# A change to a kernel

A Trainium2 kernel in Tile. Each change is traced through the code before it is run; then its result is given, and at the end why.

## The inputs

From the reference program:

~~~python
D_MODEL = 1024
BATCH = 1
SEQ = 1024
DEPTH = 2
DEC_BATCH = 8
DEC_SEQ = 4
PAST_LEN = 8192
PAGE_SIZE = 128
D_MIX = D_MODEL
D_POOL = D_MIX // 4
D_CONV = D_MIX // 4
D_MLA = D_MIX - D_POOL - D_CONV
POOL_WINDOWS = (2, 4, 8, 16)
POOL_GROUPS = len(POOL_WINDOWS)
POOL_GW = D_POOL // POOL_GROUPS
POOL_MAX = max(POOL_WINDOWS)
CONV_W = 3
N_HEADS = 4
V_DIM = D_MLA // N_HEADS
NOPE = 64
ROPE = 32
Q_LORA = 256
KV_LORA = 128
ROPE_THETA = 10000.0
QBLK = 128
EPS = 1e-6
NEG = -1e30
SM_SCALE = 1.0 / math.sqrt(NOPE + ROPE)
COL_WIDTHS = (D_POOL, D_POOL, D_CONV, D_CONV, D_CONV, D_CONV, Q_LORA, KV_LORA, ROPE, D_MLA)
D_IN = sum(COL_WIDTHS)
kernel_name = "hybrid_pool_conv_mla_decoder_step"
~~~

The reference program's inputs, by name, type and shape:

~~~text
x_prompt: float32 [1, 1024, 1024]
x_sample: float32 [8, 4, 1024]
cache_latent: float32 [2, 640, 128, 128]
cache_krope: float32 [2, 640, 128, 32]
state_pool: float32 [2, 8, 15, 256]
state_conv: float32 [2, 8, 2, 256]
page_table: int32 [8, 64]
c_prompt: float32 [1, 1024]
c_sample: float32 [8, 1024]
norm_g: float32 [2, 1024]
w_ada: float32 [2, 1024, 3072]
b_ada: float32 [2, 3072]
w_in: float32 [2, 1024, 2464]
pool_w: float32 [2, 4, 64, 64]
pool_scale: float32 [2, 256]
conv_w: float32 [2, 3, 256]
q_norm_g: float32 [2, 256]
w_uq: float32 [2, 256, 384]
qn_g: float32 [2, 64]
qr_g: float32 [2, 32]
kv_norm_g: float32 [2, 128]
kr_g: float32 [2, 32]
w_uk: float32 [2, 128, 256]
kn_g: float32 [2, 64]
w_uv: float32 [2, 128, 512]
w_out: float32 [2, 1024, 1024]
~~~

## The kernel

This version passes the check below. Parts that the changes do not touch are left out, as marked.

~~~python
import math
from contextlib import ExitStack
import numpy as np
import concourse.bass as bass
import concourse.tile as tile
from concourse import mybir
F32 = mybir.dt.float32
F32R = mybir.dt.float32r
BF16 = mybir.dt.bfloat16
I32 = mybir.dt.int32
AF = mybir.ActivationFunctionType
ALU = mybir.AluOpType
AX = mybir.AxisListType
PSUM = bass.MemoryType.PSUM
# ... lines 15 to 17 left out
DEPTH = 2
NB = 8
NT = 4
NS = NB * NT
TOK = NS + SEQ
# ... lines 23 to 25 left out
NPOOL = 640
NH = 4
NOPE = 64
ROPE = 32
HD = NOPE + ROPE
# ... lines 31 to 34 left out
QW = 416
# ... lines 36 to 39 left out
KPC = 272
ADA = [o + 2 * c + i for c in range(4) for o in (8, 0) for i in range(2)] + list(range(16, 24))
def _build(nc, tc, a, ctx):
    v, s, g, te = nc.vector, nc.scalar, nc.gpsimd, nc.tensor
    s.preload_act_table_set("natural_log_exp_and_others")
    cp = ctx.enter_context(tc.tile_pool(name="cp", bufs=1))
# ... lines 46 to 53 left out
    def banks(stage):
        psum.close()
        pools.append((psum.enter_context(tc.tile_pool(name=f"pp{len(pools)}", bufs=1, space=PSUM, reuse_waits="tile")),
                      {"cache": 3, "main": 2}[stage]))
    def ps2(name):
        pp, n = pools[-1]
        return pp.tile([128, 2, 512], F32, tag="kp", name=name, bufs=n)
    def ps1(name):
        return pools[-1][0].tile([128, 512], F32, tag="tr", name=name, bufs=2)
    def psr(name):
        return pools[-1][0].tile([128, 512], F32, tag="rp", name=name)
    def psm(name):
        return pools[-1][0].tile([128, 512], F32, tag="mi", name=name)
    def f(ap):
        return ap.bitcast(F32)
    class Carve:
        def __init__(self, t):
            self.t, self.o = t.rearrange("p a b -> p (a b)"), 0
        def tile(self, shape, *_, **__):
            n = int(np.prod(shape[1:]))
            x = self.t[0:shape[0], self.o:self.o + n]
            self.o += n
            if len(shape) == 3:
                x = x.rearrange("p (a b) -> p a b", a=shape[1])
            elif len(shape) == 4:
                x = x.rearrange("p (a b c) -> p a b c", a=shape[1], b=shape[2])
            return x
    def act(out, in_, func, **k):
        s.activation(out, in_, func, **k)
    def tt(out, x, y, op, e=None):
        (e or v).tensor_tensor(out, x, y, op)
    def mul(out, x, y, e=None):
        tt(out, x, y, ALU.mult, e)
    def add(out, x, y, e=None):
        tt(out, x, y, ALU.add, e)
    def sub(out, x, y, e=None):
        tt(out, x, y, ALU.subtract, e)
    def split(h, lo, src, e=None):
        s.copy(h, src)
        sub(lo, src, f(h), e)
    banks("main")
    cpk = cp.tile([128, sum(CPK.values())], F32, name="cpk")
    vec = cp.tile([128, 42 * DEPTH], F32, name="vec")
    tmp = slot("consts").rearrange("p a b -> p (a b)")[:, 0:sum(CPT.values())]
    nc.sync.dma_start(tmp, a["cpt"])
    part = {}
    for t, widths in ((cpk, CPK), (tmp, CPT)):
        o = 0
        for n, w in widths.items():
            part[n] = t[:, o:o + w]
            o += w
    cT = cp.tile([128, 8, 32], F32, name="cTt")
    v.memset(cT, 0.0)
    v.tensor_copy(cT[:, :, 0:9], part["cT"].rearrange("p (k r) -> p k r", k=8))
    nmask, selb = part["nmask"], part["selb"]
    rep16, bmask, pq4 = part["rep16"][0:16], part["bmask"], part["pq4"]
    vecs = [vec[:, 42 * l:42 * l + 42] for l in range(DEPTH)]
    ropet = part["ropet"].rearrange("p (m c) -> p m c", m=9)
    rcnt = part["rcnt"].rearrange("p (i c) -> p i c", i=2)
    epsT = cp.tile([128, 1], F32, name="epsT")
    v.memset(epsT, EPS)
    ones = cp.tile([128, 128], F32, name="ones")
    v.memset(ones, 1.0)
    negs = cp.tile([128, 128], F32, name="negs")
    v.memset(negs, -1.0)
    ident = cp.tile([128, 128], F32, name="ident")
    v.tensor_copy(ident, part["ident"])
    bmask16 = cp.tile([128, 2, 128], BF16, name="bmask16")
    v.tensor_copy(bmask16[:, 0], ident)
# ... lines 123 to 130 stand in the diff
    v.memset(poolw, 0.0)
    mod = [cp.tile([128, 24, 9], F32, name=f"mod{l}") for l in range(DEPTH)]
    us = cp.tile([128, 2, NB, 19], F32, name="us")
    vs = cp.tile([128, 2, NB, 6], F32, name="vs")
    def turn_f(out, in_):
        te.transpose(out, in_, ident)
    def rstd(out, ms, inv_n, tmp, e=None):
        e = e or v
        t0, t1 = tmp
        act(t0, ms, AF.Ln, scale=inv_n, bias=epsT)
        act(t0, t0, AF.Exp, scale=-0.5)
        mul(out, t0, t0, e)
        v.tensor_scalar(t1, ms, -0.5 * inv_n, -0.5 * EPS, ALU.mult, ALU.add)
        mul(out, out, t1, e)
        v.scalar_tensor_tensor(out, out, 1.5, t0, ALU.add, ALU.mult)
    def pieces(pa, pb):
        return ((pa[:, :, 0:CH], lambda d: d[:, 0:2 * CH].rearrange("p (a b) -> p a b", a=2)),
                (pb[:, 0:CH], lambda d: d[:, 2 * CH:TOK]))
    background = []
    def tick():
        if background and next(background[0], background) is background:
            background.clear()
    def proj(wts, xc, name):
        ps = [(ps2(name + "a"), ps1(name + "b")) for _ in wts]
        for k in range(8):
            hi, lo = xc(k)
            for wt, (pa, pb) in zip(wts, ps):
                outs = (pa[:, 0, 0:CH], pa[:, 1, 0:CH], pb[:, 0:CH])
                for n in range(3):
                    te.matmul(outs[n], wt[:, 0, k, :], hi[:, n * CH:(n + 1) * CH], start=(k == 0), stop=False)
                for n in range(3):
                    te.matmul(outs[n], wt[:, 0, k, :], lo[:, n * CH:(n + 1) * CH], start=False, stop=False)
                for n in range(3):
                    te.matmul(outs[n], wt[:, 1, k, :], hi[:, n * CH:(n + 1) * CH], start=False, stop=(k == 7))
            tick()
        return [pieces(*x) for x in ps]
    def proj_chunk(o, wt, xc, c, ks=range(8)):
        for k in ks:
            hi, lo = xc(k)
            mm3(o, wt[:, 0, k, :], wt[:, 1, k, :], hi[:, c], lo[:, c], k == 0, k == 7)
    def proj1(wt, xc, name):
        return proj([wt], xc, name)[0]
    def mm3(out, lh, ll, rh, rl, start=True, stop=True):
        te.matmul(out, lh, rh, start=start, stop=False)
        te.matmul(out, lh, rl, start=False, stop=False)
        te.matmul(out, ll, rh, start=False, stop=stop)
    with tc.tile_pool(name="sc", bufs=1, reuse_waits="tile") as pool:
        e = pool.tile([128, 8, 32], F32, name="siluc")
        act(e, cT, AF.Exp, scale=-1.0)
        v.tensor_scalar_add(e, e, 1.0)
        v.reciprocal(e, e)
        mul(cT, cT, e)
# ... lines 183 to 187 left out
    def ada_mm(w, ps, ks):
        for k in ks:
            j = k % 4
            te.matmul(ps[32 * j:32 * j + 32, :], cT[:, k, :], w[:, k, :], start=(k < 4), stop=(k >= 4))
    def ada_end(l, n, mg, pt):
        for c in range(4):
            turn_f(pt[:, c * 128:(c + 1) * 128], mg[:, c * 128:(c + 1) * 128])
        m = mod[l][:, 4 * n:4 * n + 4, :]
        v.tensor_reduce(m, pt.rearrange("p (c j r) -> p c r j", c=4, j=4)[:, :, 0:9, :], AX.X, ALU.add)
        bc = lambda c0, w: vecs[l][:, c0:c0 + w].unsqueeze(2).to_broadcast([128, w, 9])
# ... lines 198 to 203 left out
    def ada_copy(ps, pool, e=None):
        mg = pool.tile([128, TOK], F32, tag="un", name="adamg", bufs=4)[:, 0:512]
        if e is None:
            s.copy(mg, ps)
        else:
            e.tensor_copy(mg, ps)
        return mg
    class P:
        pass
    def load_gains(l):
        r = P()
        t = cp.tile([128, 192], F32, tag="rows", name="rows")
        nc.sync.dma_start(t, a["rows"][l].to_broadcast([128, 192]))
        v.tensor_scalar_mul(t[:, 0:32], t[:, 0:32], SM)
        r.qr, r.kr, r.kv = t[:, 0:32], t[:, 32:64], t[:, 64:192]
        r.g = cp.tile([128, 1], F32, tag="gcol", name="gcol")
        v.memset(r.g, 1.0)
        gk = part["gqk"][0:NOPE, 2 * l:2 * l + 2]
        v.scalar_tensor_tensor(r.g[0:NOPE], gk[:, 0:1], SM, gk[:, 1:2], ALU.mult, ALU.mult)
        r.g3 = cp.tile([128, 3], F32, tag="gcol3", name="gcol3")
        g3 = part["gqk3"][:, 6 * l:6 * l + 6]
        v.scalar_tensor_tensor(r.g3, g3[:, 0:3], SM, g3[:, 3:6], ALU.mult, ALU.mult)
        add(r.g3, r.g3, part["isrope"])
        return r
    def load_small_w(l, r, wp, pool):
        w = pool.tile([128, 8, 128], F32, tag="wraw", name="wsmall", bufs=2).rearrange("p a b -> p (a b)")
        wq = w[:, 0:768].rearrange("p (c n) -> p c n", c=2)
        nc.sync.dma_start(wq, a["w_uq"][l])
        nc.sync.dma_start(w[:, 768:1024], a["w_uk"][l])
        for c in range(2):
# ... lines 234 to 242 stand in the diff
        split(r.wuv[:, 0], r.wuv[:, 1], w)
    def mla_norm(l, r, raw, pool):
        n = 9
        ms = pool.tile([128, n, 3], F32, tag="nms", name="nms")
        rs = pool.tile([128, n, 3], F32, tag="nrs", name="nrs")
        ta = pool.tile([128, n, 3], F32, tag="nta", name="nta")
        tb = pool.tile([128, n, 3], F32, tag="ntb", name="ntb")
        for m in range(0, n, 2):
            w = min(2, n - m)
            sq = pool.tile([128, TOK], F32, tag="un", name="nsq", bufs=4)[:, 0:w * QW].rearrange("p (n c) -> p n c", n=w)
            act(sq, raw[:, m:m + w, :], AF.Square)
            for i, (c0, c1) in enumerate(((0, 256), (256, 384), (384, 416))):
                v.tensor_reduce(ms[:, m:m + w, i:i + 1], sq[:, :, c0:c1], AX.X, ALU.add)
        for i, w in enumerate((256, 128, 32)):
            v.tensor_scalar_mul(ms[:, :, i], ms[:, :, i], 1.0 / w)
        rstd(rs, ms, 1.0, (ta, tb))
        ckv, kr = raw[:, :, 256:384], raw[:, :, 384:416]
        for m in range(n):
            for x, i, gain in ((ckv, 1, r.kv), (kr, 2, r.kr)):
                v.scalar_tensor_tensor(x[:, m], x[:, m], rs[:, m, i:i + 1], gain, ALU.mult, ALU.mult)
        t = pool.tile([128, TOK], F32, tag="un", name="nkr", bufs=4)[:, 0:n * ROPE].rearrange("p (n c) -> p n c", n=n)
        mul(t[:, :, 0:16], kr[:, :, 16:32], ropet[:, :, 32:48])
        mul(t[:, :, 16:32], kr[:, :, 0:16], ropet[:, :, 48:64])
        mul(kr, kr, ropet[:, :, 0:32])
        add(kr, kr, t)
        nc.sync.dma_start(a["newlat"][l, 0:NS, :], ckv[0:NS, 0, :])
        nc.sync.dma_start(a["newkr"][l, 0:NS, :], kr[0:NS, 0, :])
        nc.sync.dma_start(a["newlat"][l, NS:TOK, :].rearrange("(m p) c -> p m c", p=128), ckv[:, 1:9])
        nc.sync.dma_start(a["newkr"][l, NS:TOK, :].rearrange("(m p) c -> p m c", p=128), kr[:, 1:9])
        return rs[:, :, 0:1]
    def mla_turn(raw, m, cT_):
        pc = psr("mlat")
        for c in range(3):
            turn_f(pc[:, c * 128:(c + 1) * 128], raw[:, m, c * 128:(c + 1) * 128])
        split(cT_[:, 0], cT_[:, 1], pc[:, 0:384], v)
    def mla_tile(l, r, raw, rc, m, pool, qk, cT_, nxt, vout=None):
        q, k = qk
        mul(k[:, :, NOPE:HD], raw[:, m, 384:416].unsqueeze(1).to_broadcast([128, NH, ROPE]),
            ones[:, 0:32].unsqueeze(1).to_broadcast([128, NH, ROPE]), g)
        pq = psm("qps")
        for c in range(2):
            sl = slice(c * 128, (c + 1) * 128)
            mm3(pq[:, 0:384], cT_[:, 0, sl], cT_[:, 1, sl], r.wuq[:, 0, c], r.wuq[:, 1, c], c == 0, c == 1)
        pqv = pq[:, 0:384].rearrange("p (h d) -> p h d", h=NH)
        rq = rc[:, m, :]
        act(q, pqv, AF.Copy, scale=rq)
        sq = pool.tile([128, NH, HD], F32, tag="qsq", name="qsq")
        act(sq, pqv, AF.Square, scale=rq)
        ms = pool.tile([128, 3, NH], F32, tag="qms", name="qms")
        v.tensor_reduce(ms[:, 0, :].unsqueeze(2), sq[:, :, 0:NOPE], AX.X, ALU.add)
        v.tensor_reduce(ms[:, 2, :].unsqueeze(2), sq[:, :, NOPE:HD], AX.X, ALU.add)
# ... lines 294 to 300 stand in the diff
        act(sk, pkv, AF.Square)
        if vout is not None:
            yield
            yield
            pv = psm("vps")
            mm3(pv, cT_[:, 0, sl], cT_[:, 1, sl], r.wuv[:, 0], r.wuv[:, 1])
            s.copy(vout, pv)
        rs = pool.tile([128, 3, NH], F32, tag="qrs", name="qrs")
        ta = pool.tile([128, 3, NH], F32, tag="qta", name="qta")
        tb = pool.tile([128, 3, NH], F32, tag="qtb", name="qtb")
        v.tensor_reduce(ms[:, 1, :].unsqueeze(2), sk, AX.X, ALU.add)
        v.tensor_scalar_mul(ms[:, 2, :], ms[:, 2, :], NOPE / ROPE)
        rstd(rs, ms, 1.0 / NOPE, (ta, tb))
        bc = lambda i, w: rs[:, i, :].unsqueeze(2).to_broadcast([128, NH, w])
        mul(q[:, :, 0:NOPE], q[:, :, 0:NOPE], bc(0, NOPE))
        mul(k[:, :, 0:NOPE], k[:, :, 0:NOPE], bc(1, NOPE))
        x = q[:, :, NOPE:HD]
        mul(x, x, bc(2, ROPE))
        mul(x, x, r.qr.unsqueeze(1).to_broadcast([128, NH, ROPE]))
        b = lambda c0, c1: ropet[:, m, c0:c1].unsqueeze(1).to_broadcast([128, NH, c1 - c0])
        t = sk[:, :, 0:ROPE]
        mul(t[:, :, 0:16], x[:, :, 16:32], b(32, 48))
        mul(t[:, :, 16:32], x[:, :, 0:16], b(48, 64))
        mul(x, x, b(0, 32))
# ... lines 325 to 327 left out
        if nxt is not None:
            mla_turn(raw, nxt, cT_)
# ... lines 330 to 333 left out
    def prompt_prep(l, r, raw, rc, pool):
        qk = qk_tiles(r, pool)
        cT_ = r.wp.tile([128, 2, 384])
        for m in range(8):
            V = pool.tile([128, 512], F32, tag="Vm", name="Vm")
            yield from mla_tile(l, r, raw, rc, m + 1, pool, qk, cT_, m + 2 if m < 7 else None, V)
# ... lines 340 to 343 left out
            for i in range(2):
                pt = (psr, psm)[i]("qkTp")
                for c in range(3):
                    turn_f(pt[:, c * 128:(c + 1) * 128], qk[i].rearrange("p h d -> p (h d)")[:, c * 128:(c + 1) * 128])
                if i:
                    s.copy(o[:, i].rearrange("p c t -> p (c t)"), pt[:, 0:384])
                else:
                    for c in range(3):
                        act(o[:, i, c], pt[:, c * 128:(c + 1) * 128], AF.Copy, scale=r.g3[:, c:c + 1])
# ... lines 353 to 355 left out
    S = P()
    S.R = cp.tile([128, 132], F32, name="Rnew")
    S.mn = cp.tile([128, 1], F32, name="mnew")
    def sample_prep(l, r, raw, rc, pool):
        qk = qk_tiles(r, pool)
        cT_ = r.wp.tile([128, 2, 384])
# ... lines 362 to 366 left out
        mla_turn(raw, 0, cT_)
        yield
        yield
        yield from mla_tile(l, r, raw, rc, 0, pool, qk, cT_, 1)
# ... lines 371 to 373 left out
        for i in range(2):
            pt = (psr, psm)[i]("sqkt")
# ... lines 376 to 383 left out
        pq = psm("qaps")
        for h in range(NH):
            te.matmul(pq[:, h * NS:(h + 1) * NS], wT[:, h, :], qkT[0:NOPE, 0, h, :], start=True, stop=True)
        S.qa = cp.tile([128, NB, NH, NT], F32, tag="qa", name="qa")
        v.tensor_copy(S.qa, pq[:, 0:128].rearrange("p (h b t) -> p b h t", h=NH, b=NB))
        rp = pool.tile([128, TOK], F32, tag="un", name="rp", bufs=4)[:, 0:512].rearrange("p (h j d) -> p h j d", h=NH, j=4)
        v.tensor_copy(rp, qk[0][:, :, NOPE:HD].unsqueeze(2).to_broadcast([128, NH, 4, ROPE]))
        pt = psr("qrt")
        for h in range(NH):
            turn_f(pt[:, h * 128:(h + 1) * 128], rp[:, h].rearrange("p j d -> p (j d)"))
        for j in range(4):
            q = slice(32 * j, 32 * j + 32)
            for h in range(NH):
                v.tensor_copy(BD[q, :, 16 * j + 4 * h:16 * j + 4 * h + 4],
                              pt[q, h * 128:h * 128 + NS].rearrange("p (b t) -> p b t", b=NB))
        pn = psm("newsc")
        for h in range(NH):
            te.matmul(pn[32 * h:32 * h + 32, 0:NS], qkT[:, 0, h, :], qkT[:, 1, h, :], start=True, stop=True)
        yield
        sn = pool.tile([128, NS], F32, tag="sn", name="sn")
        add(sn, pn[:, 0:NS], nmask)
        v.tensor_reduce(S.mn, sn, AX.X, ALU.max)
        nb = pool.tile([128, 1], F32, tag="snb", name="snb")
        v.tensor_scalar_mul(nb, S.mn, -1.0)
        act(sn, sn, AF.Exp, bias=nb, accum_out=S.R[:, 128:129])
        pt = psr("pnT")
        turn_f(pt[0:NS, 0:128], sn)
        pT = pool.tile([128, TOK], F32, tag="un", name="pT", bufs=4)[0:NS, 0:128]
        v.tensor_copy(pT, pt[0:NS, 0:128])
        pr = psm("Rn")
        te.matmul(pr[:, 0:128], pT, raw[0:NS, 0, 256:384], start=True, stop=True)
        v.tensor_copy(S.R[:, 0:128], pr[:, 0:128])
        yield
    NU = 2 * NB
    NSTEP = 8
    def sample_attn(l, keep, pool, warm):
# ... lines 420 to 426 stand in the diff
            off = bass.IndirectOffsetOnAxis(ap=idx[l][:, u:u + 1], axis=0)
            g.indirect_dma_start(out=dst, out_offset=None, in_=a[src], in_offset=off)
        def gather_c(u):
            if u < NU:
                h = H[u] = P()
                h.b = u // 2
                h.latc = flat(slot(f"latc{l}_{u}"), 4096)
                rows(u, h.latc, "latc")
        def gather_n(u):
            h = H[u]
            h.lat = flat(slot(f"lat{l}_{u}"), 4096)
            rows(u, h.lat, "lat")
        def gather_kr(u):
# ... lines 440 to 538 stand in the diff
        def ada_step(u, q):
            c, odd = divmod(u, 2)
            if c >= len(ada):
                return
            if not odd:
                if q == 3:
                    A.w = ada_load(*ada[c])
            elif q == 4:
                A.ps = psr("adaps")
# ... lines 548 to 554 stand in the diff
        gather_c(0)
# ... lines 556 to 580 stand in the diff
                    addrope(hp)
                elif q == 5:
                    colmax(hp)
# ... lines 584 to 618 stand in the diff
            warm(u, q)
        def tail():
# ... lines 621 to 635 stand in the diff
            newton(h)
            scale(h)
            yield
            addrope(h)
            colmax(h)
            yield
# ... lines 642 to 656 stand in the diff
        return O, M, RS, tail()
    def finish(l, sample, pool, mixM):
        O, M, RS, tail = sample
        wv = pool.tile([128, 512], F32, tag="wuvs", name="wuvs")
        nc.sync.dma_start(wv, a["w_uv"][l])
        yield from tail
        yield
        ps = psm("R")
        rs = pool.tile([128, 276], F32, tag="Rsum", name="Rsum")
        pr, pm = [rs[:, 0:130], rs[:, 130:260]], rs[:, 260:276]
        for hf in range(2):
            o = ps[:, 130 * hf:130 * hf + 130]
            for b in range(NB):
                te.matmul(o[:, 0:128], selb[:, 28 - 4 * b:156 - 4 * b], O[:, 2 * b + hf, :],
                          start=(b == 0), stop=(b == NB - 1))
            te.matmul(o[:, 128:130], RS[:, hf].rearrange("p h b t -> p (h b t)"), ones[:, 0:2],
                      start=True, stop=True)
        te.matmul(ps[:, 260:276], rep16, M, start=True, stop=True)
        v.tensor_copy(rs, ps[:, 0:276])
        yield
        mm = pool.tile([128, 16], F32, tag="mm", name="mm")
        mul(mm, pm, bmask)
        m3 = pool.tile([128, 4], F32, tag="m3", name="m3")
        v.tensor_reduce(m3[:, 0:2].unsqueeze(2), mm.rearrange("p (b f) -> p f b", f=2), AX.X, ALU.add)
        v.tensor_copy(m3[:, 2:3], S.mn)
        v.tensor_reduce(m3[:, 3:4], m3[:, 0:3], AX.X, ALU.max)
        wt = pool.tile([128, 3], F32, tag="wt", name="wt")
        sub(wt, m3[:, 0:3], m3[:, 3:4].to_broadcast([128, 3]))
        act(wt, wt, AF.Exp)
        acc = pool.tile([128, 129], F32, tag="acc", name="acc")
        v.tensor_scalar_mul(acc, S.R[:, 0:129], wt[:, 2:3])
        for hf in range(2):
            v.scalar_tensor_tensor(acc, pr[hf][:, 0:129], wt[:, hf:hf + 1], acc, ALU.mult, ALU.add)
# ... lines 690 to 695 left out
        pt = psm("accT")
# ... lines 697 to 701 left out
        py = psr("yms")
        for h in range(NH):
            te.matmul(py[:, h * NS:(h + 1) * NS], wv[:, h * 128:(h + 1) * 128], aT[:, h * NS:(h + 1) * NS],
                      start=True, stop=True)
        mul(mixM[:, :, 0:NS], py[:, 0:128].rearrange("p (h t) -> p h t", h=NH), mixM[:, :, 0:NS])
# ... lines 707 to 710 left out
    def prompt_attn(l, mixM, mixA):
        QK, VR, SRC = {}, {}, {}
# ... lines 713 to 721 left out
        def qk_part(h, part, e):
            if part == 0:
                QK[h] = slot_r(f"qkT{h}")
            i, c = part // 2, slice(512 * (part % 2), 512 * (part % 2) + 512)
            hi, lo, src = QK[h][0:HD, 2 * i, c], QK[h][0:HD, 2 * i + 1, c], SRC[h, 0][:, i, c]
            if e is s:
                s.copy(hi, src)
            else:
                mul(hi, src, ones[0:HD, 0:1].to_broadcast([HD, 512]), e)
            sub(lo, src, f(hi), g)
        def v_part(h, part):
            if not vrs:
                vrs.append(flat(slot_r("VR"), 4096).rearrange("p (b i k c) -> p b i k c", b=2, i=2, k=8))
            VR[h] = vr = vrs[0][:, h % 2]
            k = slice(4 * part, 4 * part + 4)
            split(vr[:, 0, k], vr[:, 1, k], SRC[h, 1][:, k], g)
        first = []
        def warm(u, q):
            if (u, q) == (13, 6):
                first.append(slot("src0"))
                load_qk(0, flat(first[0], 3 * SEQ))
                load_v(0, flat(first[0], 3 * SEQ))
            elif (u, q) in QKQ:
                qk_part(0, QKQ.index((u, q)), s)
            elif (u, q) in VQ:
# ... lines 747 to 752 left out
        def scores(x):
# ... lines 754 to 760 left out
            sp = ps2("sc")
            qs = slice(i * 128, (i + 1) * 128)
            cuts = [(0, n)] if n <= 512 else [(0, nh), (nh, n)]
            for c, (c0, c1) in enumerate(cuts):
                last = c1 == n
                w = slice(c0, max(c1, 256))
                mm3(sp[:, c, 0:w.stop - c0], qk[0:HD, 0, qs], qk[0:HD, 1, qs], qk[0:HD, 2, w], qk[0:HD, 3, w], True, not last)
                if last:
                    te.matmul(sp[:, c, c1 - c0 - 128:c1 - c0], bmask16[:, 0], bmask16[:, 1], start=False, stop=True)
            t.sp = sp[:, 0:len(cuts), 0:nh]
        def maxi(x):
# ... lines 772 to 774 left out
            t.mx = cp.tile([128, 2], F32, tag="pmx", name="pmx", bufs=6)
            v.tensor_reduce(t.mx[:, 0:1], t.sp, AX.XY, ALU.max, negate=True)
        def expo(x, pool):
            if x >= len(tiles):
                return
            t = st[x]
            if isinstance(pool, list):
                t.p = pool[0][:, SEQ * (x % 4):SEQ * (x % 4) + SEQ]
            else:
                t.p = pool.tile([128, SEQ], F32, tag="P", name="P", bufs=4)
            act(t.p[:, 0:t.n].rearrange("p (c k) -> p c k", c=t.sp.shape[1]), t.sp, AF.Exp,
                bias=t.mx[:, 0:1], accum_out=t.mx[:, 1:2])
            t.sp = None
        dgs = {}
        def denom(x):
            mx = dgs[x] = st[x].mx
            v.reciprocal(mx[:, 1:2], mx[:, 1:2])
        def turn(x):
# ... lines 793 to 795 left out
            for k0 in range(0, i + 1, 4):
# ... lines 797 to 800 left out
                t.pt.append((k0, w, pt[:, 0:w * 128].rearrange("p (k q) -> p k q", q=128)))
            t.p = None
        def turn_split(x, lo):
# ... lines 804 to 806 left out
            q = slice((i % 2) * 128, (i % 2) * 128 + 128)
            if lo == 0 and i % 2 == 0:
                g.memset(f(PT[:, :, i + 1, 0:128]), 0.0)
            for k0, w, pt in t.pt:
                if lo:
                    sub(PT[:, 1, k0:k0 + w, q], pt, f(PT[:, 0, k0:k0 + w, q]))
                else:
                    s.copy(PT[:, 0, k0:k0 + w, q], pt)
        gates = []
        def out_w(part):
            if part == 0:
                w0.append(slot_r(f"wo{l}"))
            wt = flat(w0[0], 2 * SEQ).rearrange("p (i k c) -> p i k c", i=2, k=8)
            k = slice(4 * part, 4 * part + 4)
            split(wt[:, 0, k], wt[:, 1, k], src[:, 0:SEQ].rearrange("p (k c) -> p k c", k=8)[:, k], g)
        def pv(x, half):
            h, i = tiles[x]
            PT, vr = PTs[(x // 2) % 2], VR[h]
            if half == 0:
                st[x].po = (psm, psr)[(x // 2) % 2]("pvo")
            po = st[x].po
            c = (i + 1) // 2
            for k in range(c) if half == 0 else range(c, i + 1):
                mm3(po[:, 0:256], vr[:, 0, k], vr[:, 1, k], PT[:, 0, k], PT[:, 1, k], k == 0, k == i)
            if half:
                for j in range(2):
                    turn_f(po[:, 256 + 128 * j:384 + 128 * j], dgs.pop(x - 1 + j)[:, 1:2].to_broadcast([128, 128]))
                gates.append((h, slice(NS + (i - 1) * 128, NS + (i + 1) * 128), po))
                st[x].po = None
        def gate():
            while gates:
                h, c, po = gates.pop()
                mul(mixM[:, h, c], po[:, 0:256], mixM[:, h, c])
                mul(mixM[:, h, c], po[:, 256:512], mixM[:, h, c])
        mx = {}
        def mix_split(k, c=slice(0, TOK), e=g):
            if k // 2 not in mx:
                mx[k // 2] = slot_r(f"mx{l}_{k // 2}")
            m = mx[k // 2]
            split(m[:, 2 * (k % 2), c], m[:, 2 * (k % 2) + 1, c], mixA[:, k, c] if k < 4 else mixM[:, k - 4, c], e)
        w0 = []
        halves = (slice(0, TOK // 2), slice(TOK // 2, TOK))
# ... lines 849 to 851 left out
        keep = kst.enter_context(tc.tile_pool(name=f"sk{l}", bufs=1, side="right", reuse_waits="tile"))
        with tc.tile_pool(name=f"sa{l}", bufs=1, reuse_waits="tile") as pool:
            banks("cache")
            sample = sample_attn(l, keep, pool, warm)
            banks("main")
        with tc.tile_pool(name=f"pa{l}", bufs=1, reuse_waits="tile") as pool:
# ... lines 858 to 861 left out
            expo(0, P0)
            scores(1)
            maxi(1)
            expo(1, P0)
# ... lines 866 to 873 left out
            for x in range(len(tiles)):
# ... lines 875 to 881 left out
                expo(x + 2, P0)
# ... lines 883 to 888 left out
                if x > 1:
                    pv(x - 1 - x % 2, x % 2)
                if x % 2 == 0 or x <= 3:
                    next(fin, None)
                if hh + 1 < NH:
                    if y < 4:
                        qk_part(hh + 1, y, s)
                    elif y < 6:
# ... lines 897 to 901 left out
                elif y == 4:
                    QK.clear()
                if x in MIX:
                    mix_split(MIX[x][0], halves[MIX[x][1]])
# ... lines 906 to 913 left out
            for i in range(2):
                pv(len(tiles) - 1, i)
# ... lines 916 to 918 left out
        return mx, flat(w0[0], 4 * SEQ).rearrange("p (j i k c) -> p j i k c", j=2, i=2, k=8)
# ... lines 920 to 923 left out
    CHUNKS = [slice(n * CH, (n + 1) * CH) for n in range(3)]
    def sumsq(acc, x, k, pool):
        q = pool.tile([128, TOK], F32, tag="un", name="sqk", bufs=4) if k else acc
        act(q, x, AF.Square)
        if k:
            add(acc, acc, q, g if k < 6 else v)
    def sumsq_first(acc, xT, pool):
        ps = ms_tiles((ps1("ms0"), ps1("ms1"), ps2("ms2")[:, 0]))
        new = lambda: pool.tile([128, TOK], F32, tag="un", name="sqk", bufs=4)
        for k in range(6):
            q = acc if k == 1 else new()
            act(q, xT(k), AF.Square)
# ... lines 936 to 938 left out
            elif k % 2 == 0:
                ms_add(ps, q, k == 0, False)
        q6, q7 = new(), acc
        for c in CHUNKS:
            act(q6[:, c], xT(6)[:, c], AF.Square)
            add(q[:, c], q[:, c], q6[:, c])
        for c in CHUNKS:
            mul(q7[:, c], xT(7)[:, c], xT(7)[:, c])
# ... lines 947 to 951 left out
    def ms_add(ps, q, start, stop):
        for p, c in zip(ps, CHUNKS):
            te.matmul(p, negs, q[:, c], start=start, stop=stop)
    def norm_x(ps, acc, pool, then):
        rsx = pool.tile([128, TOK], F32, tag="un", name="rsx", bufs=4)
        ta = pool.tile([128, TOK], F32, tag="un", name="rta", bufs=4)
        def step(i, j):
            c = CHUNKS[i]
            t0, t2 = ta[:, c], acc[:, c]
            if j == 0:
                act(t0, ps[i], AF.Ln, scale=-1.0 / D, bias=epsT)
                act(t0, t0, AF.Exp, scale=-0.5)
                act(t2, t0, AF.Square, scale=math.sqrt(0.5 / D))
            elif j == 1:
                v.scalar_tensor_tensor(t2, ps[i], D * EPS, t2, ALU.subtract, ALU.mult)
            elif j == 2:
                v.scalar_tensor_tensor(rsx[:, c], t2, 1.5, t0, ALU.add, ALU.mult)
# ... lines 969 to 971 left out
    def h_fused(l, xT, hT, k, rsx, c, e=None):
        if k % 2 == 0 and c.start == 0:
            hT.append(slot_r(f"hT{l}_{k}"))
        x = xT(k)
        hi, lo = hT[k // 2][:, 2 * (k % 2), c], hT[k // 2][:, 2 * (k % 2) + 1, c]
        m = 4 * (k // 2) + k % 2
        A, Sh = mod[l][:, m, :], mod[l][:, m + 2, :]
        if c.start == 0:
            xs = x[:, 0:NS].rearrange("p (b t) -> p b t", b=NB)
            mul(x[:, 0:NS], x[:, 0:NS], rsx[:, 0:NS])
            mul(xs, xs, A[:, 1:9].unsqueeze(2).to_broadcast([128, NB, NT]))
            add(xs, xs, Sh[:, 1:9].unsqueeze(2).to_broadcast([128, NB, NT]))
        p = slice(max(c.start, NS), c.stop)
        v.scalar_tensor_tensor(x[:, p], x[:, p], A[:, 0:1], rsx[:, p], ALU.mult, ALU.mult)
        if k == 0 and c is CHUNKS[1]:
# ... lines 987 to 989 left out
        s.copy(hi, x[:, c])
        if e is not None:
            sub(lo, x[:, c], f(hi), e)
    def h_chunk(l, xT, hT, k, c):
        if k % 2 == 0 and c.start == 0:
            hT.append(slot_r(f"hT{l}_{k}"))
        x = xT(k)
        m = 4 * (k // 2) + k % 2
        A, Sh = mod[l][:, m, :], mod[l][:, m + 2, :]
        if c.start == 0:
            xs = x[:, 0:NS].rearrange("p (b t) -> p b t", b=NB)
            mul(xs, xs, A[:, 1:9].unsqueeze(2).to_broadcast([128, NB, NT]))
            add(xs, xs, Sh[:, 1:9].unsqueeze(2).to_broadcast([128, NB, NT]))
        p = slice(max(c.start, NS), c.stop)
        v.tensor_scalar(x[:, p], x[:, p], A[:, 0:1], Sh[:, 0:1], ALU.mult, ALU.add)
        s.copy(hT[k // 2][:, 2 * (k % 2), c], x[:, c])
    def h_low(xT, hT, k, cuts):
        hi, lo = hT[k // 2][:, 2 * (k % 2)], hT[k // 2][:, 2 * (k % 2) + 1]
        for c in cuts:
            sub(lo[:, c], xT(k)[:, c], f(hi[:, c]))
    def h_cuts(k):
        return CHUNKS if k % 2 == 0 else [slice(0, TOK)]
# ... lines 1012 to 1016 left out
    def split_wq(w, t, i):
        if not w:
            w += [flat(slot_r(n), 8 * QW).rearrange("p (k c) -> p k c", k=8) for n in ("wqh", "wql")]
        c = slice(104 * i, 104 * i + 104)
        split(w[0][:, :, c], w[1][:, :, c], t, g)
# ... lines 1022 to 1046 left out
        act(y, y, AF.Exp, scale=-1.0)
# ... lines 1048 to 1051 left out
    def branch_a(l, i, hc, wts, mixA, pool):
# ... lines 1053 to 1065 left out
        bufs = [(sa, ss[:, 0]), (sb, ss[:, 1])]
        cur = (u, U)
        w = 1
        lo, hi = slice(0, 64), slice(64, 128)
# ... lines 1070 to 1123 left out
    def weight_pools(l):
        st = ExitStack()
        return (st, st.enter_context(tc.tile_pool(name=f"wp{l}", bufs=1, reuse_waits="tile")),
                st.enter_context(tc.tile_pool(name=f"un{l}", bufs=1, reuse_waits="tile")))
# ... lines 1128 to 1130 left out
    for l in range(DEPTH):
# ... lines 1132 to 1138 left out
        with tc.manual_schedule():
# ... lines 1140 to 1150 left out
            else:
# ... lines 1152 to 1157 left out
                ms = lambda i, x, start=True, stop=True: te.matmul(ps[i], negs, x[:, CHUNKS[i]], start=start, stop=stop)
# ... lines 1159 to 1179 left out
                mg = {3: ada_copy(gp, up, v)}
# ... lines 1181 to 1188 left out
            if l == 0:
                mg = {}
# ... lines 1191 to 1201 left out
            def zm(k, *parts, chunks=range(3)):
                hi, lo = hc(k)
# ... lines 1204 to 1210 left out
            def scale(ks):
                for k in ks:
                    if k not in fused:
                        c = CHUNKS[2] if l and k in EARLY else slice(0, TOK)
                        mul(xT(k)[:, c], xT(k)[:, c], rsx[:, c], g)
# ... lines 1216 to 1229 left out
            for n in range(4):
# ... lines 1231 to 1249 left out
                if n == 0:
# ... lines 1251 to 1257 left out
                    else:
                        hi = ((0, 0), (1, 0), (0, 2), (1, 2))
# ... lines 1260 to 1283 left out
            for m in range(9):
                c0 = 0 if m == 0 else NS + 128 * (m - 1)
                ps = (psr, psm)[m]("rawps") if m < 2 else ps2("rawps")[:, 0, :]
                for k in range(8):
                    hi, lo = hc(k)
# ... lines 1289 to 1324 left out
        with tc.manual_schedule():
            mx, w0 = prompt_attn(l, mixM, mixA)
# ... lines 1327 to 1332 left out
        for j in range(8):
# ... lines 1334 to 1370 left out
            def end(i, final=l + 1 == DEPTH):
# ... lines 1372 to 1378 left out
                if i == 0:
                    last.sq = up.tile([128, TOK], F32, tag="un", name="sqk", bufs=4)
# ... lines 1381 to 1428 left out
def _layout(i):
# ... lines 1430 to 1438 left out
        rows.append(np.concatenate([i[n][l] for n in ("qr_g", "kr_g", "kv_norm_g")])[None])
# ... lines 1440 to 1463 left out
    lat = i["cache_latent"].reshape(DEPTH, NPOOL, 32, 4, 128)
    d["lat"] = lat.transpose(0, 1, 3, 2, 4).reshape(DEPTH * NPOOL * 4, 4096)
    d["latc"] = lat.reshape(DEPTH, NPOOL, PAGE, 4, 32).transpose(0, 1, 3, 2, 4).reshape(DEPTH * NPOOL * 4, 4096)
    kr = i["cache_krope"].reshape(DEPTH, NPOOL, 8, 4, 4, ROPE)
# ... lines 1468 to 1484 left out
def kernel(**inputs):
# ... lines 1486 to 1493 left out
    lat, kr = r["out_newlat"], r["out_newkr"]
# ... lines 1495 to 1498 left out
    cp, cs = state(r["out_newconv"], 2)
# ... lines 1500 to 1507 left out
~~~

## The check

Each version is built for the chip and then run in the instruction-level simulator with its race detector on. The run must end, and the outputs must be finite and agree with the reference within bounds. A version can fail by a data race, a semaphore race, a deadlock, NaN or inf, wrong values, a read of memory that it has not written, or a refusal by the build. The simulator fills memory that was never written with NaN and refuses most reads of bytes that still belong to an earlier tile. Tile gives a tile its slot at its first write; tiles of one tag take their slots in the order in which the code first writes them, while other ready work may be reordered; a deadlock over slots is found when the kernel is built. The race detector takes semaphore waits and drains, with what follows from them, as order. Queue order serves between TensorE's matmuls and transposes, except in the row-tile case below; on another engine it does not order a compute instruction's write after an earlier compute instruction's read, whatever the distance. It also counts as data races, when nothing orders them, two engines on one PSUM bank and 32-partition quadrant, reads included; two matmuls from different row tiles of one tiling mode into one bank and quadrant; and two Pool instructions in which different Q7 cores both read or both write the same 16 partitions, the cores being counted from each operand's start partition. A wait on an engine's compute instruction covers its earlier compute instructions. Most reads of SBUF or PSUM bytes last written under another tensor's name are refused, padding included.

## Change 1, to the kernel above

~~~diff
--- before.py
+++ after.py
@@ -123,8 +123,7 @@
     v.tensor_copy(bmask16[:, 1], part["dmask"])
     ptr_i = cp.tile([128, 2 * NB], I32, name="ptr")
     idx = [cp.tile([128, 2 * NB], I32, name=f"idx{l}") for l in range(DEPTH)]
-    WKR = cp.tile([128, 2, 256], F32R, name="WKR")
-    WK = [cp.tile([128, KPC], F32, name=f"WK{i}") for i in range(2)]
+    WUK = cp.tile([128, 2, KPC], F32R, name="WUK")
     BD = cp.tile([128, NB, 64], F32, name="BD")
     v.memset(BD, 0.0)
     poolw = cp.tile([128, 2, 128], F32, name="poolw")
@@ -234,9 +233,7 @@
             v.tensor_scalar_mul(wq[:, c, :], wq[:, c, :], vecs[l][:, 40 + c:41 + c])
         r.wuq = wp.tile([128, 2, 2, 384])
         split(r.wuq[:, 0], r.wuq[:, 1], wq)
-        split(WKR[:, 0], WKR[:, 1], w[:, 768:1024])
-        for i in range(2):
-            v.tensor_copy(WK[i][:, 0:256], w[:, 768:1024])
+        split(WUK[:, 0, 0:256], WUK[:, 1, 0:256], w[:, 768:1024])
         w = pool.tile([128, 8, 128], F32, tag="wraw", name="wuvraw", bufs=2).rearrange("p a b -> p (a b)")[:, 0:512]
         nc.sync.dma_start(w, a["w_uv"][l])
         r.wuv = wp.tile([128, 2, 512])
@@ -294,7 +291,7 @@
         yield
         pk = psr("kps")
         sl = slice(256, 384)
-        mm3(pk[:, 0:256], cT_[:, 0, sl], cT_[:, 1, sl], WKR[:, 0], WKR[:, 1])
+        mm3(pk[:, 0:256], cT_[:, 0, sl], cT_[:, 1, sl], WUK[:, 0, 0:256], WUK[:, 1, 0:256])
         pkv = pk[:, 0:256].rearrange("p (h d) -> p h d", h=NH)
         s.copy(k[:, :, 0:NOPE], pkv)
         sk = pool.tile([128, NH, HD], F32, tag="qsq", name="ksq")[:, :, 0:NOPE]
@@ -420,7 +417,11 @@
         O = keep.tile([128, NU, 128], F32, tag="O", name="O")
         RS = keep.tile([128, 2, NH, NB, NT], F32, tag="RS", name="RS")
         M = keep.tile([16, NU], F32, tag="M", name="M")
-        pbuf = [keep.tile([128, 528], F32, tag=f"p{i}", name=f"p{i}") for i in range(2)]
+        pw = keep.tile([128, 32, 32], F32, tag="p", name="p")
+        v.memset(pw[:, NH * NT:], 0.0)
+        pbuf = pw[:, 0:NH * NT]
+        WK = [keep.tile([128, KPC], F32, tag=f"WK{i}", name=f"WK{i}") for i in range(2)]
+        WKR = [WUK, keep.tile([128, 2, KPC], F32R, tag="WKR", name="WKR")]
         H = {}
         krs, halves = [], []
         def rows(u, dst, src):
@@ -440,99 +441,112 @@
             if u < NU:
                 if not krs:
                     krs.append(slot("krs"))
-                H[u].kr = krs[0][:, u % 4, 0:1024]
+                H[u].kr = krs[0][:, u % 2, 0:1024]
                 rows(u, H[u].kr, "kr")
         def new_wk(b):
             if b < NB:
-                v.tensor_copy(WK[b % 2][:, 256:KPC], S.qa[:, b].rearrange("p h t -> p (h t)"))
-        def T(tau):
-            if tau >= NU * NSTEP:
-                return
-            h, q = H[tau // NSTEP], tau % NSTEP
-            h.lT = getattr(h, "lT", {})
-            h.lT[q] = pool.tile([128, 512], F32, tag="lT", name="lT", bufs=4)
-            v.transpose(h.lT[q], h.latc[:, 512 * q:512 * q + 512])
-            if q == NSTEP - 1:
-                h.latc = None
+                qa, w = S.qa[:, b].rearrange("p h t -> p (h t)"), WKR[b % 2]
+                v.tensor_copy(WK[b % 2][:, 256:KPC], qa)
+                split(w[:, 0, 256:KPC], w[:, 1, 256:KPC], qa)
+        def T(x):
+            if x < NU * NSTEP // 2:
+                h, k = H[x // 4], x % 4
+                h.lT = getattr(h, "lT", {})
+                h.lT[k] = pool.tile([128, 1024], F32, tag="lT", name="lT", bufs=2)
+                v.transpose(h.lT[k], h.latc[:, 1024 * k:1024 * k + 1024])
+                if k == 3:
+                    h.latc = None
+        def upper(x):
+            if x < NU * NSTEP // 2:
+                h, k = H[x // 4], x % 4
+                h.hi = getattr(h, "hi", {})
+                h.hi[k] = pool.tile([128, 512], F32R, tag="hi", name="hi", bufs=2)
+                s.copy(h.hi[k], h.lT[k][:, 512:1024])
+        def lower(x):
+            if x < NU * NSTEP // 2:
+                h, k = H[x // 4], x % 4
+                h.lo = getattr(h, "lo", {})
+                h.lo[k] = pool.tile([128, 512], F32R, tag="lo", name="lo", bufs=2)
+                sub(h.lo[k], h.lT[k][:, 512:1024], f(h.hi[k]), (v, v, g, g)[k])
         def K(h, q, j):
             if q == 0 and j == 0:
-                h.nope = keep.tile([128, 32, NH, NT], F32, tag="nope", name="nope", bufs=3)
-                h.ms = keep.tile([128, 32, NH], F32, tag="ms", name="ms", bufs=2)
+                h.nope = keep.tile([128, NH * NT, 32], F32, tag="nope", name="nope", bufs=2)
+                h.ms = keep.tile([128, NH, 32], F32, tag="ms", name="ms", bufs=2)
             if j == 0:
-                h.sq = pool.tile([128, 4, 256], F32, tag="sq", name="sq", bufs=3)
-            wk = WK[h.b % 2]
+                h.sq = pool.tile([128, 4, 256], F32, tag="sq", name="sq", bufs=2)
+            wk, wr = WK[h.b % 2], WKR[h.b % 2]
             kp = ps2("kproj")
-            lT = h.lT[q]
+            k = q // 2
             for i in range(2):
-                t = 2 * j + i
-                sl = slice(t * 128, (t + 1) * 128)
-                te.matmul(kp[:, i, 0:KPC], lT[:, sl], wk, start=True, stop=True)
+                sl = slice((2 * j + i) * 128, (2 * j + i + 1) * 128)
+                if q % 2:
+                    mm3(kp[:, i, 0:KPC], h.hi[k][:, sl], h.lo[k][:, sl], wr[:, 0], wr[:, 1])
+                else:
+                    te.matmul(kp[:, i, 0:KPC], h.lT[k][:, sl], wk, start=True, stop=True)
             act(h.sq[:, 2 * j:2 * j + 2, :], kp[:, :, 0:256], AF.Square)
             return kp
         def nope(h, q, j, kp):
             t0 = 4 * q + 2 * j
-            s.copy(h.nope[:, t0:t0 + 2].rearrange("p n h t -> p n (h t)"), kp[:, :, 256:KPC])
+            s.copy(h.nope[:, :, t0:t0 + 2].rearrange("p r n -> p n r"), kp[:, :, 256:KPC])
         def tree(h, q):
+            if q % 2 == 0:
+                halves.append((h, q // 2, pool.tile([128, 32, 32], F32, tag="t32", name="t32", bufs=2)))
             sv = h.sq.rearrange("p n (h x d) -> p (n h) x d", h=NH, x=2)
-            t32 = pool.tile([128, 16, 32], F32, tag="t32", name="t32", bufs=3)
+            t32 = halves[-1][2][:, 16 * (q % 2):16 * (q % 2) + 16]
             add(t32, sv[:, :, 0, :], sv[:, :, 1, :], g)
-            halves.append((h, q, t32))
         def red():
-            h, q, t32 = halves.pop(0)
-            v.tensor_reduce(h.ms[:, 4 * q:4 * q + 4, :].rearrange("p n (h o) -> p (n h) o", o=1), t32, AX.X, ALU.add)
+            h, k, t32 = halves.pop(0)
+            v.tensor_reduce(h.ms[:, :, 8 * k:8 * k + 8].rearrange("p h n -> p n h").unsqueeze(3),
+                            t32.rearrange("p (n h) d -> p n h d", h=NH), AX.X, ALU.add)
         def krT(h, c):
-            t = pool.tile([128, 512], F32, tag="krT", name="krT", bufs=2)
-            v.transpose(t, h.kr[:, 512 * c:512 * c + 512])
-            h.krT = getattr(h, "krT", []) + [t]
-        def rope(h, c):
-            if c == 0:
-                h.pr = (psr if h is H.get(NU - 1) else psm)("ropesc")
-            for k in range(4):
-                o = 64 * (4 * c + k)
-                te.matmul(h.pr[:, o:o + 64], h.krT[c][:, 128 * k:128 * k + 128], BD[:, h.b, :], start=True, stop=True)
+            h.krT = krs[0][:, 2, 0:1024]
+            c = slice(512 * c, 512 * c + 512)
+            v.transpose(h.krT[:, c], h.kr[:, c])
+        def rope(h):
+            h.pr = (psr if h is H.get(NU - 1) else psm)("ropesc")
+            pr = h.pr.rearrange("p (r n) -> p n r", r=NH * NT)
+            for k in range(8):
+                te.matmul(pr[:, 4 * k:4 * k + 4], h.krT[:, 128 * k:128 * k + 128],
+                          BD[:, h.b, :].rearrange("p (g r) -> p g r", g=4), start=True, stop=True)
         def lnexp(h):
-            h.t0 = keep.tile([128, 32, NH], F32, tag="ta", name="ta", bufs=2)
+            h.t0 = keep.tile([128, NH, 32], F32, tag="ta", name="ta", bufs=2)
+            h.rs = keep.tile([128, NH, 32], F32, tag="rs", name="rs", bufs=2)
             act(h.t0, h.ms, AF.Ln, scale=1.0 / NOPE, bias=epsT)
             act(h.t0, h.t0, AF.Exp, scale=-0.5)
+            act(h.rs, h.t0, AF.Square)
         def newton(h):
-            h.rs = keep.tile([128, 32, NH], F32, tag="rs", name="rs", bufs=2)
-            mul(h.rs, h.t0, h.t0)
             v.tensor_scalar(h.ms, h.ms, -0.5 / NOPE, -0.5 * EPS, ALU.mult, ALU.add)
             mul(h.rs, h.rs, h.ms)
             v.scalar_tensor_tensor(h.rs, h.rs, 1.5, h.t0, ALU.add, ALU.mult)
         def scale(h):
-            h.sc = h.nope.rearrange("p n h t -> p (n h t)")
-            mul(h.sc.rearrange("p (n t) -> p n t", t=NT), h.nope.rearrange("p n h t -> p (n h) t"),
-                h.rs.rearrange("p n (h o) -> p (n h) o", o=1).to_broadcast([128, 128, NT]), g)
+            sc = h.nope.rearrange("p (h t) n -> p h t n", h=NH)
+            mul(sc, sc, h.rs.unsqueeze(2).to_broadcast([128, NH, NT, 32]), g)
         def addrope(h):
-            add(h.sc, h.sc, h.pr)
+            add(h.nope, h.nope, h.pr.rearrange("p (r n) -> p r n", r=NH * NT))
         def colmax(h):
             h.mx = keep.tile([128, 16], F32, tag="mx", name="mx", bufs=2)
-            v.tensor_reduce(h.mx.unsqueeze(2), h.sc.rearrange("p (n r) -> p r n", r=16), AX.X, ALU.max)
+            v.tensor_reduce(h.mx.unsqueeze(2), h.nope, AX.X, ALU.max)
         def maxT(h, u):
             h.pm = (psr if u == NU - 1 else psm)("pm")
             turn_f(h.pm[0:16, 0:128], h.mx)
             v.tensor_reduce(M[:, u:u + 1], h.pm[0:16, 0:128], AX.X, ALU.max)
         def bcast(h, u):
             te.transpose(h.pm[:, 128:144], M[:, u:u + 1].to_broadcast([16, 128]), ident[0:16, 0:16])
-        def expo(h, u):
-            scv = h.sc.rearrange("p (n r) -> p n r", r=16)
-            sub(scv, scv, h.pm[:, 128:144].unsqueeze(1).to_broadcast([128, 32, 16]))
-        def expo_act(h, u):
-            act(pbuf[u % 2][:, 0:512], h.sc, AF.Exp)
-        def rowsum(h, u):
-            v.tensor_reduce(RS[:, u % 2, :, u // 2, :].unsqueeze(3),
-                            pbuf[u % 2][:, 0:512].rearrange("p (n h t) -> p h t n", h=NH, t=NT), AX.X, ALU.add)
-        def pv(h, u, q):
-            p = pbuf[u % 2]
-            if q == 0:
-                h.po = (psm if u == NU - 2 else psr)("po")
-            for j in range(4):
-                t = 4 * q + j
-                te.matmul(h.po[32 * j:32 * j + 32, 0:128], p[:, 16 * t:16 * t + 32], h.lat[:, t * 128:(t + 1) * 128],
-                          start=(q == 0), stop=(q == 7))
+        def expo(h):
+            sub(pbuf, h.nope, h.pm[:, 128:144].unsqueeze(2).to_broadcast([128, 16, 32]))
+        def expo_act():
+            act(pbuf, pbuf, AF.Exp)
+        def rowsum(u):
+            v.tensor_reduce(RS[:, u % 2, :, u // 2, :].unsqueeze(3), pbuf.rearrange("p (h t) n -> p h t n", h=NH),
+                            AX.X, ALU.add)
+        def pv(h, u):
+            h.po = (psm if u == NU - 2 else psr)("po")
+            for t in range(32):
+                j = t % 4
+                te.matmul(h.po[32 * j:32 * j + 32, 0:128], pw[:, :, t],
+                          h.lat[:, t * 128:(t + 1) * 128], start=(t < 4), stop=(t >= 28))
         def pvend(h, u):
-            v.tensor_copy(O[:, u, :], h.po[:, 0:128])
+            s.copy(O[:, u, :], h.po[:, 0:128])
             H.pop(u)
         ada = [(0, 4), (0, 5)] + [(1, n) for n in range(5)] if l == 0 else []
         A = P()
@@ -548,7 +562,7 @@
                 ada_mm(A.w, A.ps, range(8))
                 A.w = None
             elif q == 5:
-                A.mg = pool.tile([128, 512], F32, tag="adamg", name="adamg")
+                A.mg = krs[0][:, 3, 0:512]
                 s.copy(A.mg, A.ps)
             elif q == 6:
                 ada_end(*ada[c], A.mg, psr("adapt"))
@@ -556,25 +570,28 @@
         gather_c(1)
         gather_kr(0)
         gather_kr(1)
+        add(WK[0][:, 0:256], f(WUK[:, 0, 0:256]), f(WUK[:, 1, 0:256]))
         new_wk(0)
         T(0)
-        T(1)
-        T(2)
+        upper(0)
+        lower(0)
+        v.tensor_copy(WK[1][:, 0:256], WK[0][:, 0:256])
+        v.tensor_copy(WKR[1][:, :, 0:256], f(WUK[:, :, 0:256]))
         new_wk(1)
-        for i in range(2):
-            v.memset(pbuf[i][:, 512:528], 0.0)
         for tau in range(NSTEP * NU):
             u, q = divmod(tau, NSTEP)
+            x, odd = divmod(tau, 2)
             h, pu = H[u], u - 1
             hp, hpp = H.get(pu), H.get(u - 2)
-            T(tau + 3)
+            if not odd:
+                T(x + 1)
+            elif x:
+                red()
             kp = K(h, q, 0)
             nope(h, q, 0, kp)
-            if tau > 1:
-                red()
             if hp is not None:
-                if q < 2:
-                    krT(hp, q)
+                if q == 0:
+                    krT(hp, 1)
                 elif q == 2:
                     newton(hp)
                 elif q == 4:
@@ -584,35 +601,38 @@
             kp = K(h, q, 1)
             tree(h, q)
             nope(h, q, 1, kp)
+            if odd:
+                upper(x + 1)
+                lower(x + 1)
             if hp is not None:
                 if q == 1:
                     lnexp(hp)
-                elif q in (2, 3):
-                    rope(hp, q - 2)
-                    if q == 2:
-                        scale(hp)
+                elif q == 2:
+                    rope(hp)
+                    scale(hp)
                 elif q == 6:
                     maxT(hp, pu)
                 elif q == 7:
                     bcast(hp, pu)
-                    expo(hp, pu)
+                    expo(hp)
             if hpp is not None:
                 if q == 0:
-                    expo_act(hpp, u - 2)
+                    expo_act()
+                elif q == 2:
+                    rowsum(u - 2)
+                    pv(hpp, u - 2)
                 elif q == 3:
-                    rowsum(hpp, u - 2)
-                    for i in range(8):
-                        pv(hpp, u - 2, i)
-                elif q == 4:
                     pvend(hpp, u - 2)
                     hpp = None
-            if q == 5:
+            if q == 0 and u:
+                gather_kr(u + 1)
+            elif q == 3:
                 gather_n(u)
+            elif q == 6:
+                krT(h, 0)
                 gather_c(u + 2)
-            elif q == 7:
-                gather_kr(u + 2)
-            if u == NU - 1 and q in (4, 6):
-                krT(h, q // 2 - 2)
+                if u == NU - 1:
+                    krT(h, 1)
             ada_step(u, q)
             if q == 4 and u % 2 == 1 and u // 2 + 2 < NB + 1 and u > 1:
                 new_wk(u // 2 + 1)
@@ -621,15 +641,13 @@
             u = NU - 1
             h, hp = H[u], H[u - 1]
             red()
-            red()
+            expo_act()
+            lnexp(h)
+            rope(h)
+            h.kr = h.krT = A.mg = None
             krs.clear()
-            expo_act(hp, u - 1)
-            lnexp(h)
-            rope(h, 0)
-            rope(h, 1)
-            rowsum(hp, u - 1)
-            for i in range(8):
-                pv(hp, u - 1, i)
+            rowsum(u - 1)
+            pv(hp, u - 1)
             pvend(hp, u - 1)
             hp = None
             yield
@@ -642,15 +660,14 @@
             maxT(h, u)
             yield
             bcast(h, u)
-            expo(h, u)
+            expo(h)
             yield
-            expo_act(h, u)
+            expo_act()
             yield
-            rowsum(h, u)
+            rowsum(u)
             yield
             yield
-            for i in range(8):
-                pv(h, u, i)
+            pv(h, u)
             pvend(h, u)
             h = None
             yield
~~~

### Trace

1. The hunks in order.
 - cp: `WKR` [128,2,256] and two `WK` [128,272] become one `WUK` [128,2,272] F32R.
 - `load_small_w`: one split into `WUK[:, i, 0:256]`; the `WK` copies go.
 - `mla_tile`: mm3 reads `WUK[:, i, 0:256]`.
 - keep pool: `pw` [128,32,32] with rows 16 to 31 zeroed, `pbuf` its first 16 rows; `WK` pair and a second `WKR` in keep.
 - main hunk: kr in `u % 2`, krT in row 2 of the krs slot; `T` does 1024 columns, lT bufs 2; new hi/lo tags; odd q uses mm3; nope, ms, rs and pr become row-major in r or h; nope bufs 2, sq bufs 2, t32 [128,32,32] bufs 2; single `pbuf`; pv reads `pw[:, :, t]`; pvend on ScalarE.
 - `ada_step`: `A.mg` in krs row 3.
 - setup: WK and WKR fills, `T(0)`, `upper(0)`, `lower(0)`.
 - loop and tail: new positions, one `red()` in the tail.

2. WUK ownership. `split(WUK[:, 0, 0:256], WUK[:, 1, 0:256], ...)` writes columns 0:256 before mla_tile reads them. Columns 256:272 are written by `new_wk(0)` through `WKR[0]`, and mla_tile never reads those. `WK[0][:, 0:256]` is hi plus lo, about fp32 accurate. `WK[1]` copies `WK[0]`; `WKR[1][:, :, 0:256]` copies WUK; `new_wk(1)` fills their tails. K first touches b=1 at u=2. All bytes have a writer under their own name.

3. Does new_wk overwrite operands in use? It fires at q=4 for u=3,5,...,13 with b=2..7. At u=3, K reads b=1 (buffers 1) and `new_wk(2)` writes buffers 0, last read at u=1. At u=13, b=6 is in use and buffers 1 are written. Closed by `w = ... WKR[b % 2]`.

4. T/upper/lower/K. Trip tau=0: T(1) into the second lT slot; K(q=0) reads `lT[0][:, sl]`, sl within 0:512, tiles t=0..3. tau=1: K reads hi[0], lo[0], made from `lT[k][:, 512:1024]`, t=4..7; then upper(1), lower(1) read lT(1). tau=2: T(2) takes lT(0)'s slot, whose last readers (upper(0), lower(0), K at tau 0) stand earlier. hi(x+1) is written at tau 2x+1, hi(x-1) last read at tau 2x-1. Middle, u=5 q=6: x=23, T(24) reads H[6].latc, gathered at u=4 q=6. Last, tau=126: T(64) is stopped by `x < NU * NSTEP // 2`. A DVE transpose works in independent 32×32 blocks, so 1024 columns give the same blocks as two 512s.

5. Operands. mm3 has both sides F32R, the even path both F32. Output is 272 fp32, inside one 2 KiB bank, one bank per i. The `lower` subtraction on Pool for k=2,3 has SBUF operands only, all starting at partition 0, so each core keeps its own 16 partitions.

6. tree/red. At tau 0 and 1 the two 16-row halves of the first t32 are filled. tau=2 appends the second entry. tau=3: `elif x: red()` pops the first, complete, before the tree of tau 3, whose `halves[-1]` is the second. Third t32 at tau=4 follows that red. Pops at x=1..63 take 0..62; the tail's single `red()` takes 63. lnexp(hp) at q=1 follows the red of x=4u, which pops x=4u-1, the k=3 quarter of u-1. Rows are (n h), matching `"p (n h) d -> p n h d"`, and out [128,8,4,1] matches in [128,8,4,32].

7. Is nope with two buffers a slot deadlock? nope(u) is first written at u q=0. nope(u-2)'s last access is `sub(pbuf, h.nope, ...)` at u-1 q=7, ahead in code. H[u-2] still holds a reference until q=3; does that hold the slot? In the passing code `h.lT` kept eight lT tiles with four buffers, and ms(u-2) stayed in H when ms(u) was first written. References therefore do not hold a tagged slot. ms, ta, rs follow the same count: two live at most.

8. Single pbuf. expo(u-1) at u q=7, exp at u+1 q=0, rowsum and pv at u+1 q=2, next expo at u+1 q=7. Tail: unit 14 is exponentiated and consumed before `expo(h)` for 15. `pw[:, :, t]` is 32 columns: r=0..15 probabilities, 16..31 from `v.memset(pw[:, NH * NT:], 0.0)`. Every t=0..31 column is written. The four j go to four quadrants; `start=(t < 4)` clears one quadrant of the bank each, as the Trainium skill's PSUM page gives zero regions per bank and quadrant.

9. rope. `pr[:, 4k:4k+4]` is [128,4,16], n step 1 and r step 32; rhs is BD as (g r), [128,4,16]; column 16j+r goes to n=4k+j, the old index with axes exchanged. Eight times 64 is 512, so addrope reads only written words. Each matmul is its own group, so a later start clears only bits, not data.

10. krs rows. kr(0) in row 0: read by krT(h0,0) at u=0 q=6 and krT(h0,1) at u=1 q=0; then `gather_kr(2)` at u=1 q=0 overwrites it. kr(15) is gathered at u=14 q=0 into row 1. krT row 2: rope(u-1) reads at u q=2, krT(h,0) writes at u q=6. At u=15 both halves are made at q=6 and the tail ropes them before `krs.clear()`. Row 3 is only A.mg: q=5 write, q=6 read, c up to 6, u up to 13. `A.mg = None` is legal at l=1 too.

11. latc and lat. T for k=3 runs at q=4, then gather_c(u+2) at q=6; pvend(u-2) at q=3 precedes gather_n(u) at q=3 (hpp is dropped first). The peaks stay two and two. Whether a `warm` allocation at q=4 is tighter rests on left-out lines; lat is only swapped earlier, and the same set is live by q=5.

12. PSUM single-bank tags. psm: pr q=2 to addrope q=4, pm q=6 to q=7. psr: po q=2, copied q=3, adaps q=4, adapt q=6. Tail: pr(15) psr, po(14) psm, then pm(15) psr after addrope, po(15) psr after expo. No use crosses.

13. Row-major arithmetic. newton's `mul(rs, rs, ms)` starts from Square(t0), the old t0·t0. scale broadcasts rs over t. colmax reduces n. pm[:, 128:144] is per r and broadcast over n. rowsum uses (h t) n. RS and O keep their layouts. O written by ScalarE reads PSUM, which that engine may do.

14. Space. cp −2048 B. keep: p 4224→4096, nope −2048, WK +2176, WKR +2176, sum +2176. sa in layer 0: lT 0, sq −4096, t32 +2048, krT −4096, adamg −2048, hi and lo +8192, sum 0. Net is +128 B per partition in layer 0's sample attention; the total cannot be formed from the printed lines.

15. Weighing. No fault was found. The riskiest new accesses are the shared krT row, closed by rope at q=2 before `krT(h, 0)` at q=6, and nope with two buffers, closed by expo at q=7. The remaining doubt is the 128 B of growth and the hidden slot lines. The forecast is that the version should pass.

Verdict before the run: it passes the check (chance of passing: 87 in 100).

### Result

The version passed the check. It also gave the right result on a Trainium2 chip.

## Why change 1 passed

A near version was refused by the build:

~~~text
AssertionError: matmul: the stationary operand (lhsT) lowers to [[512, 128], [0, 2], [32, 16]], which must be a [K, M] pattern with exactly one free dimension (got 3 dims including the partition dim); slice or rearrange lhsT so its free dims merge (the compiler back end: "RHS AP can only have one free dimension")
  line 1340, in _build: mx, w0 = prompt_attn(l, mixM, mixA)
  line 869, in prompt_attn: sample = sample_attn(l, keep, pool, warm)
  line 621, in sample_attn: pv(hpp, u - 2)
  line 546, in pv: te.matmul(h.po[32 * j:32 * j + 32, 0:128], pbuf[:, :, t].unsqueeze(1).to_broadcast([128, 2, 16]),
~~~

From that version to this one (the hunks that bear on the fault; 12 others are left out):

~~~diff
--- before.py
+++ after.py
@@ -417,10 +414,13 @@
     NU = 2 * NB
     NSTEP = 8
-    LOW = {1: v, 3: g}
     def sample_attn(l, keep, pool, warm):
         O = keep.tile([128, NU, 128], F32, tag="O", name="O")
         RS = keep.tile([128, 2, NH, NB, NT], F32, tag="RS", name="RS")
         M = keep.tile([16, NU], F32, tag="M", name="M")
-        pbuf = keep.tile([128, NH * NT, 32], F32, tag="p", name="p")
+        pw = keep.tile([128, 32, 32], F32, tag="p", name="p")
+        v.memset(pw[:, NH * NT:], 0.0)
+        pbuf = pw[:, 0:NH * NT]
+        WK = [keep.tile([128, KPC], F32, tag=f"WK{i}", name=f"WK{i}") for i in range(2)]
+        WKR = [WUK, keep.tile([128, 2, KPC], F32R, tag="WKR", name="WKR")]
         H = {}
         krs, halves = [], []
@@ -544,5 +544,5 @@
             for t in range(32):
                 j = t % 4
-                te.matmul(h.po[32 * j:32 * j + 32, 0:128], pbuf[:, :, t].unsqueeze(1).to_broadcast([128, 2, 16]),
+                te.matmul(h.po[32 * j:32 * j + 32, 0:128], pw[:, :, t],
                           h.lat[:, t * 128:(t + 1) * 128], start=(t < 4), stop=(t >= 28))
         def pvend(h, u):
~~~

The likeliest break was the stationary operand of `pv`. It has to supply 32 columns for `h.po[32 * j:32 * j + 32, 0:128]`, while a row-major `pbuf` holds only 16 rows per t. The near version filled the gap with `pbuf[:, :, t].unsqueeze(1).to_broadcast([128, 2, 16])`. The build refused that matmul: it lowers to `[[512, 128], [0, 2], [32, 16]]`, two free dims, and steps 0 and 32 do not merge. The rule, exactly one free dimension for lhsT, comes from the message.

Here `pw = keep.tile([128, 32, 32], ...)` has 32 real rows, so `pw[:, :, t]` is [[1024, 128], [32, 32]]: one free dim of step 32. Rows 16 to 31 are filled once by `v.memset(pw[:, NH * NT:], 0.0)`, and `expo` and `expo_act` write only `pbuf = pw[:, 0:NH * NT]`, so every stationary column is written. The earlier passing kernel used `p[:, 16 * t:16 * t + 32]`, one contiguous run, with columns 512:528 zeroed for t=31.

The view `BD[:, h.b, :].rearrange("p (g r) -> p g r", g=4)` is a moving operand, and the message's rule names only lhsT.

The trace in hindsight. The forecast was right. Step 8 comes nearest: it counts 32 columns and finds the writer of rows 16 to 31, but never tests the operand's form. Among the matmuls, step 5 tests legality only for the projection ones, and step 15 ranks krT and nope as riskiest, so the refused place was passed by. Step 11 is false where it says "the same set is live by q=5": `gather_c(u + 2)` now stands at q=6, so the set the old code reached at q=5 is complete one step later. Steps 11 and 14 rested partly on left-out lines. The pass settles the slot doubt and the growth of 128 B per partition in layer 0's sample attention (−2048 + 2176 + 0).

To carry over. When a buffer feeding a matmul's stationary side is re-laid out, write out the operand's step and count pairs and check that they merge into one free dimension; then find who writes any padding rows it now covers.
